# A change to a kernel

A Trainium2 kernel in raw Bass. Each change is traced through the code before it is run; then its result is given, and at the end why.

## The inputs

From the reference program:

~~~python
D_MODEL = 1024
BATCH = 1
SEQ = 512
DEPTH = 1
MLA_HEADS = 8
MLA_Q_LORA = 256
MLA_KV_LORA = 128
MLA_NOPE = 64
MLA_ROPE = 32
MLA_V = 64
MLA_QK = MLA_NOPE + MLA_ROPE
MLA_WIDTH = MLA_HEADS * MLA_V
ROPE_THETA = 10000.0
FOX_HEADS = 8
FOX_HEAD_DIM = 64
FOX_WIDTH = FOX_HEADS * FOX_HEAD_DIM
Q_BLOCK = 128
IN_SPLIT_SIZES = (MLA_Q_LORA, MLA_KV_LORA, MLA_ROPE, FOX_WIDTH, FOX_WIDTH, FOX_WIDTH, FOX_HEADS, D_MODEL, D_MODEL)
IN_COLS = MLA_Q_LORA + MLA_KV_LORA + MLA_ROPE + 3 * FOX_WIDTH + FOX_HEADS + 2 * D_MODEL
N_EXPERTS = 64
N_GROUPS = 8
TOPK_GROUPS = 4
TOP_K = 6
D_EXPERT = 256
D_SHARED = 256
ROUTED_SCALE = 2.5
EXPERT_BLOCK = 128
N_MOD = 6
NORM_EPS = 1e-6
NEG_INF = -1e30
HEAD_DIM = 64
H_NSA = 4
H_DIL = 6
H_SB = 6
DIL_PAIRS = ((128, 1), (512, 4), (2048, 16))
N_DIL_GROUPS = len(DIL_PAIRS)
H_PER_DIL = H_DIL // N_DIL_GROUPS
CMP_LEN = 32
CMP_STRIDE = 16
CMP_HIDDEN = 128
SEL_BLOCK = 64
SEL_TOPK = 16
WIN_NSA = 512
D_FF = 4 * D_MODEL
RMS_EPS = 1e-6
def setup_inputs(seed=0):
    out = dict(first_inputs(seed))
    for name, value in second_inputs(seed + 1).items():
        if name != "x":
            out[name + "_2"] = value
    return out
def setup_inputs(seed=0):
    import zlib
    import numpy as np
    out = dict(_drawn_inputs(seed))
    spreads = {}
    factors = {'g_mix_norm': 3.141,
     'g_q_lat': 8.0,
     'g_kv_lat': 6.682,
     'norm_mix_2': 4.624,
     'norm_mlp_2': 3.387,
     'qk_gain_nsa_2': 8.0,
     'qk_gain_dil_2': 8.0,
     'cmp_pe_2': 2.871}
    for name, (base, spread) in spreads.items():
        noise = np.random.default_rng([zlib.crc32(name.encode()), seed]).standard_normal(out[name].shape)
        drawn = base * np.exp(spread * noise) if base else spread * noise
        out[name] = jnp.asarray(drawn.astype(out[name].dtype))
    for name, factor in factors.items():
        out[name] = (out[name] * factor).astype(out[name].dtype)
    return out
~~~

## The kernel

This version passes the check below. Parts that the changes do not touch are left out, as marked.

~~~python
from contextlib import ExitStack, contextmanager
import concourse.bass as bass
from concourse import mybir
F32 = mybir.dt.float32
BF16 = mybir.dt.bfloat16
I32 = mybir.dt.int32
U32 = mybir.dt.uint32
ACT = mybir.ActivationFunctionType
ALU = mybir.AluOpType
AX = mybir.AxisListType
P = 128
S = 512
NT = S // P
D = 1024
KD = D // P
# ... lines 16 to 22 left out
E = 64
NG = 8
TOPG = 4
TOPK = 6
F = 256
BLOCKS = S * TOPK // P + E
# ... lines 29 to 34 left out
FF = 4 * D
class Chain:
    def __init__(self, eng, sem):
        self.eng, self.sem, self.base, self.n = eng, sem, 0, 0
# ... lines 39 to 42 left out
class Ctx:
    def __init__(self, nc, ctx):
        self.nc, self.ctx, self.stage_sems = nc, ctx, []
    def sem(self, name):
        self.stage_sems.append(self.nc.alloc_semaphore(name))
        return self.stage_sems[-1]
# ... lines 49 to 55 left out
    def sb(self, name, shape, dt=F32, ctx=None):
        return (ctx or self.ctx).enter_context(self.nc.sbuf_tensor(name, shape, dt))
    def dram(self, name, shape, dt=F32):
        return self.nc.dram_tensor(name, shape, dt).ap()
def bcast_rows(row, n):
    return row.broadcast_to([P, n])
def setup_stage(g, io):
    nc = g.nc
    with g.stage() as st:
# ... lines 65 to 76 left out
        NS = 6 * D // 512
# ... lines 78 to 80 left out
        def _(sp):
# ... lines 82 to 88 left out
            sp.dma_start(g.mod[:], bcast_rows(io["b_mod"], 6 * D)).then_inc(s_const, 16)
# ... lines 90 to 92 left out
            with sp.Fori(0, NS // 3 - 1) as i:
                for j in range(3):
                    sp.wait_ge(s_ps, 3 * i + j + 1)
                    sp.dma_start(w[:, j], wmod[:, :, bass.ds((3 * i + j + 3) * 512, 512)]).then_inc(s_w[j], 16)
# ... lines 97 to 101 left out
        def _(dve):
# ... lines 103 to 106 left out
            link(nc.vector.memset(g.ones[:], 1.0))
# ... lines 108 to 110 left out
            with dve.Fori(0, NS // 3) as i:
                for j in range(3):
                    dve.wait_ge(s_ps, 3 * i + j + 1)
                    m = g.mod[:, bass.ds((3 * i + j) * 512, 512)]
# ... lines 115 to 130 left out
def norm_stage(g, name, gain, hT, scale=None, shift=None, h_dram=None, out_x=None):
    nc = g.nc
    with g.stage() as st:
        h = g.x if out_x else g.sb(name + "_h", [P, NT, D], ctx=st)
        junk = g.sb(name + "_junk", [P, NT, D], ctx=st) if out_x else h
        gain_sb = g.sb(name + "_gain", [P, D], ctx=st)
# ... lines 137 to 141 left out
        s_t = g.sem(name + "_turned")
# ... lines 143 to 146 left out
        def _(sp):
            sp.dma_start(gain_sb[:], bcast_rows(gain, D)).then_inc(s_gain, 16)
            if h_dram is not None:
# ... lines 150 to 154 left out
        def _(act):
# ... lines 156 to 160 left out
            if not out_x:
                for t in range(NT):
                    act.wait_ge(s_t, 2 * t + 1)
                    nc.scalar.copy(hT[:, 0:4, t * P:t * P + P], g.ps[:, 2 * t, :].rearrange("p (k q) -> p k q", k=4))
        @block.vector
        def _(dve):
            link = Chain(dve, s_dve)
            dve.wait_ge(s_gain, 16)
            if scale is not None:
                link(nc.vector.scalar_tensor_tensor(gain_sb[:], scale, 1.0, gain_sb[:], ALU.add, ALU.mult))
            dve.wait_ge(s_sq, NT)
            nc.vector.tensor_scalar(stat[:, 1, :], stat[:, 0, :], 1.0 / D, EPS, ALU.mult, ALU.add).then_inc(s_ms, 1)
            dve.wait_ge(s_sq, NT + 1)
            link(nc.vector.reciprocal(stat[:, 1, :], stat[:, 2, :]))
            for t in range(NT):
                ins = nc.vector.scalar_tensor_tensor(h[:, t, :], g.x[:, t, :], stat[:, 1, t:t + 1], gain_sb[:],
                                                     ALU.mult, ALU.mult)
                if shift is not None:
# ... lines 179 to 181 left out
            if not out_x:
                for t in range(NT):
                    dve.wait_ge(s_t, 2 * t + 2)
                    nc.vector.tensor_copy(hT[:, 4:8, t * P:t * P + P],
                                          g.ps[:, 2 * t + 1, :].rearrange("p (k q) -> p k q", k=4))
        if not out_x:
            @block.tensor
            def _(pe):
                for t in range(NT):
                    pe.wait_ge(s_h, t + 1)
                    for half in range(2):
# ... lines 193 to 195 left out
                        tr.then_inc(s_t, 1)
def turn_stage(g, name, rows, width, cols, dram=None):
    nc = g.nc
    n = width // P
    with g.stage() as st:
        s_t = g.sem(name + "_turned")
        s_act = g.sem(name + "_act_evacuated")
        s_dve = g.sem(name + "_dve_evacuated")
        s_st = g.sem(name + "_stored")
        block = st.enter_context(nc.Block())
        if dram is not None:
            @block.sync
            def _(sp):
                for k in range(n):
                    sp.wait_ge((s_act, s_dve)[k % 2], k // 2 + 1)
                    sp.dma_start(dram[k * P:k * P + P, :], cols[:, k, :]).then_inc(s_st, 16)
                sp.wait_ge(s_st, 16 * n)
        @block.tensor
        def _(pe):
            for k in range(n):
# ... lines 216 to 219 left out
                tr.then_inc(s_t, 1)
        @block.scalar
        def _(act):
            for k in range(0, n, 2):
                act.wait_ge(s_t, k + 1)
                nc.scalar.copy(cols[:, k, :], g.ps[:, k % 8, :]).then_inc(s_act, 1)
        @block.vector
        def _(dve):
            for k in range(1, n, 2):
                dve.wait_ge(s_t, k + 1)
                nc.vector.tensor_copy(cols[:, k, :], g.ps[:, k % 8, :]).then_inc(s_dve, 1)
def project1_stage(g, io, hT, t1):
# ... lines 232 to 235 left out
    with g.stage() as st:
# ... lines 237 to 245 left out
        s_st = g.sem("fox_qk_stored")
# ... lines 247 to 268 left out
        def _(sp):
# ... lines 270 to 273 left out
            for side in range(2):
# ... lines 275 to 277 left out
                sp.dma_start(dst, qk[:, side]).then_inc(s_st, 16)
            sp.wait_ge(s_st, 32)
# ... lines 280 to 327 left out
def latent_stage(g, io, t1):
    nc = g.nc
    lat, rope = t1["lat"], t1["rope"]
    with g.stage() as st:
# ... lines 332 to 343 left out
        s_t = g.sem("latent_turned")
# ... lines 345 to 350 left out
        s_st = g.sem("kpe_and_forget_stored")
# ... lines 352 to 359 left out
        def _(sp):
# ... lines 361 to 364 left out
            sp.dma_start(t1["kpe_dram"], kpe[:, 0, :]).then_inc(s_st, 16)
            sp.wait_ge(s_k, 2)
            sp.dma_start(t1["fqa_dram"][:, 0, :], fg[:, 4, :]).then_inc(s_st, 16)
            sp.dma_start(t1["fqa_dram"][:, 1, :], fg[:, 3, :]).then_inc(s_st, 16)
            sp.dma_start(t1["fka_dram"][:, 0, :], fg[:, 3, :]).then_inc(s_st, 16)
            sp.dma_start(t1["fka_dram"][:, 1, :], fg[:, 5, :]).then_inc(s_st, 16)
            sp.wait_ge(s_st, 80)
        @block.scalar
        def _(act):
# ... lines 374 to 380 left out
            nc.scalar.activation(fg[:, 1, :], fg[:, 0, :], ACT.Exp).then_inc(s_acts, 1)
# ... lines 382 to 387 left out
        def _(dve):
# ... lines 389 to 409 left out
            link(nc.vector.scalar_tensor_tensor(fg[:, 0, :], t1["fl"][:], 0.0, fg[:, 2, :], ALU.min, ALU.subtract))
# ... lines 411 to 425 left out
            for k in range(3):
                dve.wait_ge(s_t, k + 1)
                nc.vector.tensor_copy(t1["latT"][:, k, :], g.ps[:, k, :])
        @block.tensor
        def _(pe):
            pe.wait_ge(s_n, NT)
            for k in range(3):
                for t in range(NT):
                    tr = nc.tensor.transpose(g.ps[:, k, t * P:t * P + P], lat[:, t, k * P:k * P + P], g.ident[:])
                tr.then_inc(s_t, 1)
def up_stage(g, io, t1):
    nc = g.nc
    MLA_SCALE = 96 ** -0.5
    with g.stage() as st:
# ... lines 440 to 453 left out
        s_st = g.sem("up_stored")
# ... lines 455 to 459 left out
        def _(sp):
# ... lines 461 to 468 left out
            sp.dma_start(t1["qn_dram"].rearrange("(t p) s -> p t s", p=P), qn[:]).then_inc(s_st, 16)
            sp.wait_ge(s_act, 8)
            sp.dma_start(t1["kn_dram"].rearrange("(t p) s -> p t s", p=P), kn[:]).then_inc(s_st, 16)
            sp.wait_ge(s_rot, 2)
            sp.dma_start(t1["qp_dram"].rearrange("(t p) s -> p t s", p=P), qp[:, :, 0, :]).then_inc(s_st, 16)
            sp.wait_ge(s_st, 48)
# ... lines 475 to 518 left out
def at_least(eng, sem, base, value):
    if not isinstance(base, int) or base + value > 0:
        eng.wait_ge(sem, base + value)
# ... lines 522 to 528 left out
def lagging(base, u, lag, drain):
    if (isinstance(base, int) and base == 0 and u < lag) or (drain and u >= lag):
        return None
    return (u - lag) % 8, u < lag
def fetch_heads(g, eng, heads, q, kk, q_parts, k_parts, s_qk, s_s):
    def fetch(head, j):
        for dst, parts in ((q, q_parts), (kk, k_parts)):
            r = 0
            for src, n, row in parts:
                eng.dma_start(dst[r:r + n, j, :], src[bass.ds(row(head), n), :]).then_inc(s_qk[j], 16)
# ... lines 539 to 545 left out
def attention_stage(g, name, heads, q_parts, k_parts, v, out, mask, stats=None):
# ... lines 547 to 549 left out
    with g.stage() as st:
# ... lines 551 to 554 left out
        stats = g.sb(name + "_stats", [P, 2, 4 * heads], ctx=st) if stats is None else stats
# ... lines 556 to 559 left out
        s_p = g.sem(name + "_probs_ready")
        s_t = g.sem(name + "_turned")
# ... lines 562 to 571 left out
        def _(pe):
            def body(i, base, drain):
                for u in range(8):
                    j, t = u // 4, u % 4
                    n = (t + 1) * P
                    if not drain:
                        if t == 0:
                            pe.wait_ge(s_qk[j], loads * i + loads)
                        at_least(pe, s_m, base, u - 3)
                        at_least(pe, s_p, base, u - 3)
# ... lines 582 to 586 left out
                    if (at := lagging(base, u, LT, drain)) is not None:
                        a = at[0]
                        at_least(pe, s_p, base, u - LT + 1)
                        at_least(pe, s_pt, base, u - LT - 1)
# ... lines 591 to 593 left out
                        tr.then_inc(s_t, 1)
                    if (at := lagging(base, u, LV, drain)) is not None:
                        a, head = at[0], 2 * i + at[0] // 4 - 2 * at[1]
                        at_least(pe, s_pt, base, u - LV + 1)
                        at_least(pe, s_od, base, u - LV - 1)
# ... lines 599 to 604 left out
        def _(act):
            def body(i, base, drain):
                for u in range(8):
                    n = (u % 4 + 1) * P
                    if not drain:
                        at_least(act, s_t, base, u - 3)
                        at_least(act, s_m, base, u + 1)
                        col = bass.ds(8 * i + u, 1)
                        nc.scalar.activation(p[:, u % 4, 0:n], g.ps[:, u % 4, 0:n], ACT.Exp, bias=stats[:, 0, col],
                                             accum_out=stats[:, 1, col]).then_inc(s_p, 1)
                    if (at := lagging(base, u, LT, drain)) is not None:
                        a = at[0]
                        at_least(act, s_t, base, u - LT + 1)
                        at_least(act, s_o, base, u - LT - 3)
# ... lines 619 to 623 left out
        def _(dve):
            def body(i, base, drain):
                for u in range(8):
                    if not drain:
                        at_least(dve, s_s, base, u + 1)
                        nc.vector.tensor_reduce(stats[:, 0, bass.ds(8 * i + u, 1)], g.ps[:, u % 4, 0:(u % 4 + 1) * P],
                                                AX.X, ALU.max, negate=True).then_inc(s_m, 1)
                    if (at := lagging(base, u, LV, drain)) is not None:
                        a, head = at[0], 2 * i + at[0] // 4 - 2 * at[1]
                        at_least(dve, s_p, base, u - LV + 1)
                        nc.vector.reciprocal(rl[:, a:a + 1], stats[:, 1, bass.ds(8 * i + u - LV, 1)]).then_inc(s_rl, 1)
                        at_least(dve, s_rl, base, u - LV + 1)
                        at_least(dve, s_o, base, u - LV + 1)
# ... lines 637 to 639 left out
def merge_stage(g, io, oT, gates, merged):
    nc = g.nc
    with g.stage() as st:
        w = g.sb("wo", [P, 2, 4, D], ctx=st)
# ... lines 644 to 666 left out
        def _(dve):
            link = Chain(dve, s_dve)
            for c in range(8):
                t, n = c // 2, c % 2
                dve.wait_ge(s_ps, c + 1)
                for j in range(2):
                    col = j * D + n * 512
# ... lines 674 to 680 left out
def add_product_stage(g, name, colsT, w_dram, kt, gate=None):
    nc = g.nc
    with g.stage() as st:
        w = g.sb(name + "_w", [P, kt, D], ctx=st)
# ... lines 685 to 702 left out
        def _(dve):
            link = Chain(dve, s_dve)
            for c in range(8):
# ... lines 706 to 708 left out
                if gate is None:
# ... lines 710 to 722 left out
def block1_mixer(g, io, dbg):
    nc = g.nc
    with ExitStack() as a:
        fq, fk = g.dram("fq_T", [HW, S]), g.dram("fk_T", [HW, S])
        fqa, fka = g.dram("fq_extra", [H1, 2, S]), g.dram("fk_extra", [H1, 2, S])
        qn, kn, qp, kpe = (g.dram(n, [r, S]) for n, r in (("qn_T", HW), ("kn_T", HW), ("qp_T", H1 * ROPE), ("kpe_T", ROPE)))
        t1 = {"fq_dram": fq, "fk_dram": fk, "fqa_dram": fqa, "fka_dram": fka, "qn_dram": qn, "kn_dram": kn,
              "qp_dram": qp, "kpe_dram": kpe}
        gates = t1["gates"] = g.sb("gates", [P, NT, 2 * D], ctx=a)
        with ExitStack() as b:
            t1["v_fox"] = g.sb("v_fox", [P, NT, HW], ctx=b)
            t1["v_mla"] = g.sb("v_mla", [P, NT, HW], ctx=b)
            with ExitStack() as c:
# ... lines 736 to 738 left out
                with ExitStack() as d:
                    hT = g.sb("h1T", [P, KD, S], ctx=d)
                    norm_stage(g, "mix1", io["g_mix_norm"], hT, scale=g.mod[:, D:2 * D], shift=g.mod[:, 0:D])
# ... lines 742 to 749 left out
            attention_stage(g, "mla", H1, [(qn, NOPE, lambda h: h * NOPE), (qp, ROPE, lambda h: h * ROPE)],
                            [(kn, NOPE, lambda h: h * NOPE), (kpe, ROPE, lambda h: h * 0)],
                            lambda b, h: t1["v_mla"][:, b, bass.ds(h * DH, DH)],
                            lambda t, h: o[:, t, bass.ds(h * DH, DH)], causal)
            fqa2, fka2 = fqa.rearrange("h r s -> (h r) s"), fka.rearrange("h r s -> (h r) s")
            attention_stage(g, "fox", H1, [(fq, DH, lambda h: h * DH), (fqa2, 2, lambda h: h * 2)],
                            [(fk, DH, lambda h: h * DH), (fka2, 2, lambda h: h * 2)],
                            lambda b, h: t1["v_fox"][:, b, bass.ds(h * DH, DH)],
                            lambda t, h: o[:, t, bass.ds(h * DH + HW, DH)], causal)
# ... lines 759 to 764 left out
            turn_stage(g, "mergeturn", merged, D, oT)
            add_product_stage(g, "out1", oT, io["w_out"][0], KD, gate=g.mod[:, 2 * D:3 * D])
def shared_stage(g, io, hT, acc):
    nc = g.nc
    with g.stage() as st:
        wg = g.sb("shg", [P, KD, F], ctx=st)
        wu = g.sb("shu", [P, KD, F], ctx=st)
        wd = g.sb("shd", [P, 2, D], ctx=st)
# ... lines 773 to 820 left out
def route_stage(g, io, hT, r):
    nc = g.nc
    with g.stage() as st:
# ... lines 824 to 834 left out
        oh = g.sb("onehot", [P, NT, TOPK, E], ctx=st)
        tmp = g.sb("route_tmp", [P, TOPK, E], ctx=st)
# ... lines 837 to 841 left out
        asg = g.sb("assignment_ids", [P, NT, TOPK], I32, ctx=st)
        lists = g.sb("row_lists", [P, BLOCKS + 4], I32, ctx=st)
        rb = g.sb("row_blocks", [BLOCKS + 4, P], I32, ctx=st)
        rbf = g.sb("row_blocks_f", [BLOCKS + 4, P], ctx=st)
# ... lines 846 to 858 left out
        NB = BLOCKS + 4
        @block.sync
        def _(sp):
# ... lines 862 to 870 left out
            sp.wait_ge(s_scat, 16 * NT * TOPK)
# ... lines 872 to 874 left out
        def _(pool):
# ... lines 876 to 878 left out
            for t in range(NT):
                for k in range(TOPK):
                    pool.indirect_dma_start(
                        r["row_asg"], bass.IndirectOffsetOnAxis(ap=r["dest"][:, t, k:k + 1], axis=0),
                        asg[:, t, k:k + 1], None).then_inc(s_scat, 16)
        @block.tensor
        def _(pe):
# ... lines 886 to 892 left out
            for t in range(NT):
                for b in range(t + 1):
                    mm = nc.tensor.matmul(g.ps[:, 4 + t, 0:E], g.tri[:] if b == t else g.ones[:], A[:, b, :],
                                          start=b == 0, stop=b == t)
                mm.then_inc(s_ps, 1)
            for b in range(NT):
                mm = nc.tensor.matmul(g.ps[:, 0, 0:E], g.ones[:], A[:, b, :], start=b == 0, stop=b == NT - 1)
# ... lines 900 to 908 left out
        def _(dve):
# ... lines 910 to 941 left out
            for t in range(NT):
                for k in range(TOPK):
# ... lines 944 to 947 left out
            v.memset(cnt[:, 4, :], 1.0).then_inc(s_A, 1)
            for t in range(NT):
                link(v.tensor_tensor(tmp[:], oh[:, t], sc[:, t, :].unsqueeze(1).broadcast_to([P, TOPK, E]), ALU.mult))
                link(v.tensor_reduce(r["gate"][:, t, :], tmp[:], AX.X, ALU.add))
                link(v.tensor_reduce(gsum[:, 0, t:t + 1], r["gate"][:, t, :], AX.X, ALU.add))
                link(v.reciprocal(gsum[:, 1, t:t + 1], gsum[:, 0, t:t + 1]))
                link(v.tensor_scalar(r["gate"][:, t, :], r["gate"][:, t, :], gsum[:, 1, t:t + 1], ROUTED_SCALE,
                                     ALU.mult, ALU.mult))
            dve.wait_ge(s_ps, 2 * NT + 1)
            link(v.tensor_copy(cnt[:, 0, :], g.ps[:, 0, 0:E]))
            link(v.tensor_scalar(cnt[:, 1, :], cnt[:, 0, :], 0.0, None, ALU.is_gt))
            for j in range(1, NT):
                link(v.scalar_tensor_tensor(cnt[:, 1, :], cnt[:, 0, :], float(P * j), cnt[:, 1, :], ALU.is_gt, ALU.add))
            link(v.tensor_tensor_scan(cnt[:, 2, :], cnt[:, 4, :], cnt[:, 1, :], 0.0, ALU.mult, ALU.add))
            link(v.tensor_tensor(cnt[:, 3, :], cnt[:, 2, :], cnt[:, 1, :], ALU.subtract))
            link(v.tensor_scalar(cnt[:, 3, :], cnt[:, 3, :], float(P), None, ALU.mult))
            for t in range(NT):
                link(v.tensor_tensor(row[:, t, :], g.ps[:, 4 + t, 0:E], cnt[:, 3, :], ALU.add))
                link(v.tensor_tensor(tmp[:], oh[:, t], row[:, t, :].unsqueeze(1).broadcast_to([P, TOPK, E]), ALU.mult))
                link(v.tensor_reduce(gf[:, t, 0:TOPK], tmp[:], AX.X, ALU.add))
                link(v.tensor_copy(r["dest"][:, t, :], gf[:, t, 0:TOPK]))
            v.tensor_copy(r["n_col"][:], cnt[:, 2, E - 1:E]).then_inc(s_dest, 1)
            link(v.tensor_scalar(be[:, 0:E], cnt[:, 2, :], g.iota[:, P:P + 1], None, ALU.is_le))
            link(v.tensor_reduce(be[:, E:E + 1], be[:, 0:E], AX.X, ALU.add))
            link(v.tensor_scalar(be[:, E:E + 1], be[:, E:E + 1], float(E - 1), None, ALU.min))
            v.tensor_copy(r["be_col"][:], be[:, E:E + 1]).then_inc(s_be, 1)
            dve.wait_ge(s_rb, 16)
            v.tensor_copy(rbf[:], rb[:]).then_inc(s_rbf, 1)
# ... lines 976 to 982 stand in the diff
    STEPS = BLOCKS + 4
    with g.stage() as st:
        wgu = g.sb("wgu", [P, R, KD, 2 * F], ctx=st)
        wd = g.sb("wd", [P, R, 2, D], ctx=st)
        idx = g.sb("row_index", [P, 2], I32, ctx=st)
        oidx = g.sb("out_index", [P, 2], U32, ctx=st)
        xg = g.sb("xg", [P, 2, D], ctx=st)
        xT = g.sb("xgT", [P, 2, KD, P], ctx=st)
        sg = g.sb("exp_sig", [P, F], ctx=st)
        h = g.sb("exp_h", [P, F], ctx=st)
        hT = g.sb("exp_hT", [P, 2, 2, P], ctx=st)
        y = g.sb("exp_y", [P, 2, D], ctx=st)
        s_w = [g.sem(f"expert_weights_loaded{i}") for i in range(R)]
# ... lines 996 to 1001 stand in the diff
        s_xd = g.sem("rows_turned_dve_copied")
        s_gu = g.sem("gate_up_ready")
        s_sg = g.sem("expert_sigmoid_ready")
        s_g = g.sem("expert_gate_ready")
        s_h = g.sem("expert_hidden_ready")
        s_ht = g.sem("hidden_turned")
        s_hc = g.sem("hidden_turned_copied")
        s_dn = g.sem("down_ready")
        s_ya = g.sem("y_act_copied")
        s_yd = g.sem("y_dve_copied")
        s_st = [g.sem(f"y_stored{i}") for i in range(2)]
        wg_d = io["w_exp_gate"][0].rearrange("e (k p) f -> e p k f", p=P)
        wu_d = io["w_exp_up"][0].rearrange("e (k p) f -> e p k f", p=P)
        wd_d = io["w_exp_down"][0].rearrange("e (k p) n -> e p k n", p=P)
        block = st.enter_context(nc.Block())
        def steps(eng, body, first_only=None):
            for u in range(R):
                body(u, u, True)
            with eng.Fori(1, STEPS // R) as i:
                for u in range(R):
                    body(R * i + u, u, False, i)
        def used_blocks(eng):
            return eng.value_load(r["n_col"][0:1, 0:1], min_val=24, max_val=BLOCKS)
        @block.sync
        def _(sp):
            used = used_blocks(sp)
            def fetch(b, u):
                e = sp.value_load(r["be_row"][0:1, bass.ds(b, 1)], min_val=0, max_val=E - 1)
                sp.dma_start(wgu[:, u, :, 0:F], wg_d[bass.ds(e, 1)].rearrange("a p k f -> p (a k) f")).then_inc(s_w[u], 16)
                sp.dma_start(wgu[:, u, :, F:2 * F], wu_d[bass.ds(e, 1)].rearrange("a p k f -> p (a k) f")).then_inc(s_w[u], 16)
                sp.dma_start(wd[:, u], wd_d[bass.ds(e, 1)].rearrange("a p k n -> p (a k) n")).then_inc(s_w[u], 16)
            def body(b, u, first, i=0):
                if first:
                    fetch(b, u)
                    return
                with sp.If(b < used):
                    sp.wait_ge(s_dn, b - 3)
                    fetch(b, u)
            steps(sp, body)
        @block.gpsimd
        def _(pool):
            used = used_blocks(pool)
            def gather(b, u, first, i=0):
                if not (first and u < 2):
                    pool.wait_ge(s_xt, b - 1)
                nc.gpsimd.tensor_copy(idx[:, u % 2:u % 2 + 1], r["row_tok"][:, bass.ds(b, 1)]).then_inc(s_i, 1)
# ... lines 1048 to 1054 stand in the diff
                nc.gpsimd.tensor_copy(oidx[:, u % 2:u % 2 + 1], r["row_asg_cols"][:, bass.ds(b - 4, 1)]).then_inc(s_oi, 1)
# ... lines 1056 to 1062 stand in the diff
                    return
                with pool.If(b < used + 4):
# ... lines 1065 to 1070 stand in the diff
        @block.tensor
        def _(pe):
            used = used_blocks(pe)
            def turn_rows(b, u, i, first):
                pe.wait_ge(s_x[u % 2], 32 * i + 16 * (u // 2) + 16)
                if not (first and u == 0):
                    pe.wait_ge(s_xa, b)
                    pe.wait_ge(s_xd, b)
                for k in range(KD):
                    tr = nc.tensor.transpose(g.ps[:, k // 4, (k % 4) * P:(k % 4) * P + P],
                                             xg[:, u % 2, k * P:k * P + P], g.ident[:])
                tr.then_inc(s_xt, 1)
            def down(b, u, first):
                o = (u - 1) % R
                pe.wait_ge(s_hc, b)
                if not (first and u == 1):
                    pe.wait_ge(s_ya, b - 1)
                    pe.wait_ge(s_yd, b - 1)
                for n in range(2):
                    for k in range(2):
                        mm = nc.tensor.matmul(g.ps[:, 5 + n, :], hT[:, o % 2, k, :], wd[:, o, k, n * 512:n * 512 + 512],
                                              start=k == 0, stop=k == 1)
                mm.then_inc(s_dn, 1)
            def step(b, u, first, i):
                pe.wait_ge(s_w[u], 48 * i + 48)
                pe.wait_ge(s_xa, b + 1)
                pe.wait_ge(s_xd, b + 1)
                if not (first and u < 2):
                    pe.wait_ge(s_h, b - 1)
# ... lines 1100 to 1122 left out
        def _(act):
# ... lines 1124 to 1127 left out
            def copy_y(b, u, first, i):
                o = (u - 1) % 2
                act.wait_ge(s_dn, b)
                if not (first and u < 3):
                    act.wait_ge(s_st[o], 32 * i + 16 * ((u - 3) // 2) + 16)
# ... lines 1133 to 1155 left out
        def _(dve):
# ... lines 1157 to 1160 left out
            def copy_y(b, u, first, i):
                o = (u - 1) % 2
                dve.wait_ge(s_dn, b)
                if not (first and u < 3):
                    dve.wait_ge(s_st[o], 32 * i + 16 * ((u - 3) // 2) + 16)
# ... lines 1166 to 1188 left out
def combine_stage(g, r, acc, gate_f):
    nc = g.nc
    with g.stage() as st:
        yk = g.sb("yk", [P, 3, NT, D], ctx=st)
        s_y = [g.sem(f"y_loaded{i}") for i in range(3)]
        s_used = g.sem("y_added")
        s_dve = g.sem("combine_dve_steps")
        block = st.enter_context(nc.Block())
        @block.sync
        def _(sp):
            for k in range(TOPK):
                if k >= 3:
                    sp.wait_ge(s_used, 4 * (k - 2))
                sp.dma_start(yk[:, k % 3], r["y"][k * S:k * S + S, :].rearrange("(t p) d -> p t d", p=P)).then_inc(s_y[k % 3], 16)
        @block.vector
        def _(dve):
            link = Chain(dve, s_dve)
            for k in range(TOPK):
                dve.wait_ge(s_y[k % 3], 16 * (k // 3) + 16)
                for t in range(NT):
                    if k:
                        dve.wait_ge(s_used, 4 * (k - 1) + t + 1)
                    nc.vector.scalar_tensor_tensor(acc[:, t, :], yk[:, k % 3, t, :], r["gate"][:, t, k:k + 1],
                                                   acc[:, t, :], ALU.mult, ALU.add).then_inc(s_used, 1)
            for t in range(NT):
                dve.wait_ge(s_used, 4 * (TOPK - 1) + t + 1)
                link(nc.vector.tensor_tensor(acc[:, t, :], acc[:, t, :], gate_f, ALU.mult))
                nc.vector.tensor_tensor(g.x[:, t, :], g.x[:, t, :], acc[:, t, :], ALU.add)
def moe(g, io, dbg):
# ... lines 1218 to 1224 stand in the diff
             "row_asg_cols": g.sb("row_asg_cols", [P, BLOCKS + 4], U32, ctx=a),
             "row_tok": g.sb("row_tok", [P, BLOCKS + 4], I32, ctx=a)}
        acc = g.sb("moe_acc", [P, NT, D], ctx=a)
        with ExitStack() as b:
            hT = g.sb("h2T", [P, KD, S], ctx=b)
            norm_stage(g, "ffn1", io["g_ffn_norm"], hT, scale=g.mod[:, 4 * D:5 * D], shift=g.mod[:, 3 * D:4 * D],
                       h_dram=r["h"])
            shared_stage(g, io, hT, acc)
            route_stage(g, io, hT, r)
        expert_stage(g, io, r)
        combine_stage(g, r, acc, g.mod[:, 5 * D:6 * D])
def project2_stage(g, io, hT, p2):
    nc = g.nc
    w_in = io["w_in_2"][0].rearrange("(k p) n -> p k n", p=P)
    slabs = [(c, min(512, W2 - c)) for c in range(0, W2, 512)]
    with g.stage() as st:
        w = g.sb("win2", [P, 3, KD, 512], ctx=st)
        s_w = [g.sem(f"win2_loaded{i}") for i in range(3)]
        s_ps = g.sem("proj2_ready")
        s_act = g.sem("proj2_act_evacuated")
        s_dve = g.sem("proj2_dve_evacuated")
        block = st.enter_context(nc.Block())
        @block.sync
        def _(sp):
            for s, (c, width) in enumerate(slabs):
                if s >= 3:
                    sp.wait_ge(s_ps, 4 * (s - 2))
                sp.dma_start(w[:, s % 3, :, 0:width], w_in[:, :, c:c + width]).then_inc(s_w[s % 3], 16)
# ... lines 1253 to 1328 left out
def compressed_stage(g, io, kvT, qT, o_c):
# ... lines 1330 to 1332 left out
    with g.stage() as st:
# ... lines 1334 to 1362 left out
        s_x = g.sem("cmp_exponentials_ready")
        s_p = g.sem("cmp_probs_ready")
        s_t = g.sem("cmp_turned")
# ... lines 1366 to 1382 left out
        def _(pe):
# ... lines 1384 to 1399 left out
            pe.wait_ge(s_p, 1)
            for b in range(4):
                for i in range(4 * b, 4 * b + 4):
                    tr = nc.tensor.transpose(g.ps[0:N, b, (i % 4) * P:(i % 4) * P + P], p[:, i, :], g.ident[:])
                tr.then_inc(s_t, 1)
# ... lines 1405 to 1412 left out
        def _(act):
# ... lines 1414 to 1418 left out
            nc.scalar.activation(p[:], p[:], ACT.Exp).then_inc(s_x, 1)
            for b in range(4):
                act.wait_ge(s_t, b + 1)
                nc.scalar.copy(pT[:, 4 * b:4 * b + 4, :], g.ps[0:N, b, :].rearrange("p (i q) -> p i q", q=P)).then_inc(s_tc, 1)
        @block.vector
        def _(dve):
# ... lines 1425 to 1443 left out
            link(v.tensor_tensor(kc[:, 2, :], kc[:, 1, :], kc[:, 1, :], ALU.mult))
            link(v.tensor_reduce(ms[:, 0:1], kc[:, 2, :], AX.X, ALU.add))
            v.tensor_scalar(ms[:, 1:2], ms[:, 0:1], 1.0 / DH, EPS, ALU.mult, ALU.add).then_inc(s_ms, 1)
            dve.wait_ge(s_rt, 1)
            link(v.reciprocal(ms[:, 3:4], ms[:, 2:3]))
            v.scalar_tensor_tensor(kc[:, 0, :], kc[:, 1, :], ms[:, 3:4], gain[:], ALU.mult, ALU.mult).then_inc(s_kn, 1)
            dve.wait_ge(s_kt, 1)
            v.tensor_copy(kcT[0:DH, 0:N], g.ps[0:DH, 4, 0:N]).then_inc(s_kc, 1)
            dve.wait_ge(s_s, 1)
            for h in range(H_NSA):
                ins = v.tensor_tensor(p[:, 4 * h:4 * h + 4, :], g.ps[:, 5, 4 * h * N:4 * (h + 1) * N].rearrange("p (i n) -> p i n", n=N),
                                      mk[:, 1, :, 0:N], ALU.add)
            link(ins)
            link(v.tensor_reduce(m[:, 0, :], p[:], AX.X, ALU.max))
            v.tensor_tensor(p[:], p[:], m[:, 0, :].unsqueeze(2).broadcast_to([P, 16, N]), ALU.subtract).then_inc(s_e, 1)
            dve.wait_ge(s_x, 1)
            for h in range(H_NSA):
                ins = v.tensor_tensor(p[:, 4 * h:4 * h + 4, :], p[:, 4 * h:4 * h + 4, :], mk[:, 0, :, 0:N], ALU.mult)
            link(ins)
            link(v.tensor_reduce(m[:, 1, :], p[:], AX.X, ALU.add))
            link(v.tensor_scalar(m[:, 1, :], m[:, 1, :], 1e-30, None, ALU.max))
            link(v.reciprocal(m[:, 2, :], m[:, 1, :]))
            v.tensor_tensor(p[:], p[:], m[:, 2, :].unsqueeze(2).broadcast_to([P, 16, N]), ALU.mult).then_inc(s_p, 1)
            for b in range(2):
                dve.wait_ge(s_o, b + 1)
                v.tensor_copy(o_c[:, 8 * b:8 * b + 8, :], g.ps[:, 6 + b, :].rearrange("p (i d) -> p i d", d=DH))
def stick_stage(g, heads, q_parts, k_parts, v, out, mask):
    nc = g.nc
    LT, LV = 3, 5
# ... lines 1473 to 1481 stand in the diff
        s_qk = [g.sem(f"sb_qk_loaded{i}") for i in range(2)]
        s_s = g.sem("sb_scores_ready")
        s_ab = g.sem("sb_abs_ready")
        s_ex = g.sem("sb_exp_ready")
        s_ln = g.sem("sb_log_ready")
        s_sp = g.sem("sb_softplus_ready")
        s_su = g.sem("sb_sums_ready")
        s_x = g.sem("sb_exponents_ready")
        s_p = g.sem("sb_weights_ready")
        s_t = g.sem("sb_turned")
        s_pt = g.sem("sb_turned_copied")
        s_o = g.sem("sb_values_ready")
        s_od = g.sem("sb_out_done")
        s_one = g.sem("sb_ones_ready")
        loads = 16 * (len(q_parts) + len(k_parts))
        block = st.enter_context(nc.Block())
        @block.sync
        def _(sp):
            fetch_heads(g, sp, heads, q, kk, q_parts, k_parts, s_qk, s_s)
        @block.tensor
        def _(pe):
            def body(i, base, drain):
                for u in range(8):
                    j, t = u // 4, u % 4
                    n = (t + 1) * P
                    if not drain:
                        if t == 0:
                            pe.wait_ge(s_qk[j], loads * i + loads)
                        at_least(pe, s_ab, base, u - 3)
                        at_least(pe, s_x, base, u - 3)
                        mk, first = mask(i, t)
                        nc.tensor.matmul(g.ps[:, u % 4, 0:n], q[:, j, t * P:t * P + P], kk[:, j, 0:n],
                                         start=True, stop=False)
                        nc.tensor.matmul(g.ps[:, u % 4, first:n], g.identb[:], mk,
                                         start=False, stop=True).then_inc(s_s, 1)
                    if (at := lagging(base, u, LT, drain)) is not None:
                        a = at[0]
                        at_least(pe, s_p, base, u - LT + 1)
                        at_least(pe, s_pt, base, u - LT - 1)
                        for b in range(a % 4 + 1):
                            tr = nc.tensor.transpose(g.ps[:, 4 + a % 2, b * P:b * P + P], p[:, a % 4, b * P:b * P + P],
                                                     g.ident[:])
                        tr.then_inc(s_t, 1)
                    if (at := lagging(base, u, LV, drain)) is not None:
                        a, head = at[0], 2 * i + at[0] // 4 - 2 * at[1]
                        at_least(pe, s_pt, base, u - LV + 1)
                        at_least(pe, s_od, base, u - LV - 1)
                        for b in range(a % 4 + 1):
                            mm = nc.tensor.matmul(g.ps[:, 6 + a % 2, 0:DH], pt[:, a % 4, b, :], v(b, head),
                                                  start=b == 0, stop=b == a % 4)
                        mm.then_inc(s_o, 1)
            turns(pe, heads, body)
# ... lines 1534 to 1555 stand in the diff
            nc.vector.memset(ones[:], 1.0).then_inc(s_one, 1)
            dve.wait_ge(s_one, 1)
# ... lines 1558 to 1574 stand in the diff
                        at_least(dve, s_o, base, u - LT - 3)
                        nc.vector.tensor_copy(pt[:, a % 4, 0:a % 4 + 1, :],
                                              g.ps[:, 4 + a % 2, 0:(a % 4 + 1) * P].rearrange("p (b s) -> p b s", s=P)
                                              ).then_inc(s_pt, 1)
                    if (at := lagging(base, u, LV, drain)) is not None:
# ... lines 1580 to 1585 stand in the diff
    with g.stage() as st:
        lse = g.sb("lse", [P, 24], ctx=st)
        tmp = g.sb("gated", [P, 2, H_NSA, DH], ctx=st)
        al = g.sb("alpha", [P, 3, 8], ctx=st)
        mx = g.sb("lse_max", [P, 3, 8], ctx=st)
        s_ln = g.sem("log_sums_ready")
        s_e = g.sem("lse_exponents_ready")
        s_x = g.sem("lse_exponentials_ready")
        s_dve = g.sem("gather_dve_steps")
        block = st.enter_context(nc.Block())
        @block.scalar
        def _(act):
            nc.scalar.activation(lse[:], stats[:, 1, :], ACT.Ln).then_inc(s_ln, 1)
            act.wait_ge(s_e, 1)
            nc.scalar.activation(al[:], al[:], ACT.Exp).then_inc(s_x, 1)
        @block.vector
        def _(dve):
            link = Chain(dve, s_dve)
            v = nc.vector
            dve.wait_ge(s_ln, 1)
            link(v.tensor_tensor(lse[:], lse[:], stats[:, 0, :], ALU.subtract))
            link(v.tensor_tensor(mx[:, 0, :], lse[:, 0:8], lse[:, 8:16], ALU.max))
            link(v.tensor_tensor(mx[:, 0, :], mx[:, 0, :], lse[:, 16:24], ALU.max))
            v.tensor_tensor(al[:], lse[:].rearrange("p (g a) -> p g a", a=8), mx[:, 0:1, :].broadcast_to([P, 3, 8]),
                            ALU.subtract).then_inc(s_e, 1)
            for t in range(NT):
                gt = gates[:, t, :].rearrange("p (h b) -> p h b", b=3)
                c3 = cat[:, t, 0:256].rearrange("p (h d) -> p h d", d=DH)
                branches = [o_c[:].rearrange("p (h t) d -> p t h d", t=NT)[:, t]]
# ... lines 1615 to 1622 left out
            dve.wait_ge(s_x, 1)
# ... lines 1624 to 1637 left out
def mlp_up_stage(g, io, hT, u):
# ... lines 1639 to 1641 left out
    with g.stage() as st:
# ... lines 1643 to 1649 left out
        def _(sp):
            for j in range(2):
                sp.dma_start(w[:, j], w_up[:, :, j * 512:j * 512 + 512]).then_inc(s_w[j], 16)
            with sp.Fori(1, NS // 2) as i:
                for j in range(2):
                    sp.wait_ge(s_ps, 8 * i - 4 + 4 * j)
                    sp.dma_start(w[:, j], w_up[:, :, bass.ds((2 * i + j) * 512, 512)]).then_inc(s_w[j], 16)
        @block.tensor
        def _(pe):
            def body(i, base):
                for j in range(2):
                    pe.wait_ge(s_w[j], 16 * i + 16)
                    for m in range(4):
                        c = 4 * j + m
                        at_least(pe, s_sq, base, c - 7)
# ... lines 1665 to 1672 left out
        def _(act):
            with act.Fori(0, NS // 2) as i:
                for c in range(8):
                    act.wait_ge(s_ps, 8 * i + c + 1)
                    dst = u[:, bass.ds(8 * i + c, 1), :].rearrange("p a s -> p (a s)")
                    nc.scalar.activation(dst, g.ps[:, c, :], ACT.Relu).then_inc(s_re, 1)
        @block.vector
        def _(dve):
            with dve.Fori(0, NS // 2) as i:
                for c in range(8):
                    dve.wait_ge(s_re, 8 * i + c + 1)
                    dst = u[:, bass.ds(8 * i + c, 1), :].rearrange("p a s -> p (a s)")
                    nc.vector.tensor_tensor(dst, dst, dst, ALU.mult).then_inc(s_sq, 1)
def mlp_down_stage(g, io, u, out):
# ... lines 1687 to 1689 left out
    with g.stage() as st:
# ... lines 1691 to 1693 left out
        s_x = g.sem("x_ready")
# ... lines 1695 to 1698 left out
        def _(sp):
# ... lines 1700 to 1704 left out
            for n in range(2):
                sp.wait_ge(s_x, NT * n + NT)
# ... lines 1707 to 1719 left out
        def _(dve):
            for n in range(2):
                for t in range(NT):
                    dve.wait_ge(s_ps, NT * (4 * n + 3) + t + 1)
                    xs = g.x[:, t, n * 512:n * 512 + 512]
                    nc.vector.tensor_tensor(xs, g.ps[:, 4 * n + t, :], xs, ALU.add).then_inc(s_x, 1)
def block2(g, io, dbg, out):
    colsT = g.dram("heads_T", [N_COLS * DH, S])
    with ExitStack() as a:
# ... lines 1729 to 1735 left out
        with ExitStack() as b:
            cols = g.sb("cols2", [P, N_COLS // 2, S], ctx=b)
            with ExitStack() as c:
                qk = g.sb("qk2", [P, NT, N_COLS * DH], ctx=c)
                heads2_stage(g, io, p2, qk, gates)
                turn_stage(g, "heads2", qk, N_COLS * DH, cols, dram=colsT)
# ... lines 1742 to 1749 left out
        for j, (nm, kh) in enumerate((("sel", K_SEL), ("win", K_WIN))):
            attention_stage(g, nm, H_NSA, [(colsT, DH, lambda h: (h + Q_NSA) * DH), (aq, 2, lambda h: (h + H_DIL) * 2)],
                            [(colsT, DH, lambda h, kh=kh: h * 0 + kh * DH), (ak, 2, lambda h: h * 0)],
                            lambda b, h, j=j: p2[:, b, C2_KV + (3 + 2 * j) * DH:C2_KV + (4 + 2 * j) * DH],
                            lambda t, h, j=j: o_nsa[:, t, bass.ds(h * DH + 256 * j, DH)], causal)
        attention_stage(g, "dil", H_DIL, [(colsT, DH, lambda h: (h + Q_DIL) * DH), (aq, 2, lambda h: h * 2)],
                        [(colsT, DH, lambda h: (h + K_DIL) * DH), (ak, 2, lambda h: h * 0)],
                        lambda b, h: p2[:, b, bass.ds(h * DH + C2_B + 768, DH)],
                        lambda t, h: o_dil[:, t, bass.ds(h * DH, DH)],
                        lambda i, t: (g.mask[:, bass.ds(i + 2, 1), 384 - t * P:512].rearrange("p a s -> p (a s)"), 0),
                        stats=stats)
        stick_stage(g, H_SB, [(colsT, DH, lambda h: (h + Q_SB) * DH)], [(colsT, DH, lambda h: (h + K_SB) * DH)],
                    lambda b, h: p2[:, b, bass.ds(h * DH + C2_C + 768, DH)],
                    lambda t, h: cat[:, t, bass.ds(h * DH + 384, DH)],
# ... lines 1764 to 1780 left out
def build(nc, io, out, dbg={}, upto=9):
    with ExitStack() as ctx:
        g = Ctx(nc, ctx)
        g.ps = ctx.enter_context(nc.psum_tensor("ps", [P, 8, 512], F32))
        g.x = g.sb("x", [P, NT, D])
# ... lines 1786 to 1788 left out
        g.ones = g.sb("ones", [P, P])
# ... lines 1790 to 1792 left out
        with ExitStack() as b1:
            g.mod = g.sb("mod", [P, 6 * D], ctx=b1)
# ... lines 1795 to 1812 left out
def constants():
# ... lines 1814 to 1818 left out
    mask = np.stack([np.where(m, 0, NEG) for m in keep], axis=1).astype(f)
    freq = np.power(f(10000.0), -(np.arange(16, dtype=f) / f(16)))
    rope = np.stack([freq[np.arange(P) % 16], np.where(np.arange(P) % 32 < 16, -1, 1)], axis=1).astype(f)
    iota = np.concatenate([np.broadcast_to(np.arange(P), (P, P)), np.arange(P)[:, None] + P * np.arange(8)[None]], axis=1).astype(f)
    slopes = np.exp2(f(-8.0) * np.arange(1, 11, dtype=f) / f(10)).astype(f)
    t = np.arange(S, dtype=f)
    alibi_q = np.stack([-slopes[:, None] * t, np.broadcast_to(slopes[:, None], (10, S))], axis=1).astype(f)
    alibi_k = np.stack([np.ones(S), t]).astype(f)
    ends = 16 * np.arange(32) + 31
    alibi_c = np.stack([np.ones(32), ends]).astype(f)
    tok = np.arange(S).reshape(NT, P).T[:, :, None]
    seen = ((tok >= ends) & (np.arange(32) < N_CMP))
    cmp_mask = np.stack([seen.astype(f), np.where(seen, 0, NEG).astype(f)], axis=1)
    return {"const_ident": np.eye(P, dtype=f), "const_tri": np.triu(np.ones((P, P), f), 1), "const_mask": mask,
            "const_rope": rope, "const_iota": iota, "const_alibi_q": alibi_q.reshape(20, S), "const_alibi_k": alibi_k,
            "const_alibi_c": alibi_c, "const_cmp_mask": cmp_mask.astype(f),
            "const_assignments": (np.arange(TOPK * S, dtype=np.int32).reshape(TOPK, NT, P).transpose(2, 1, 0)).copy(),
            "const_pad_rows": TOPK * S + np.arange((BLOCKS + 4) * P, dtype=np.int32)[:, None]}
def kernel(**inputs):
# ... lines 1838 to 1846 left out
    out = nc.dram_tensor("out_0", (S, D), F32, kind="ExternalOutput").ap()
    build(nc, io, out)
    r = _run(nc, [arrays], core_ids=[0])
    return r.results[0]["out_0"].reshape(1, S, D)
~~~

## The check

Each version is built for the chip and then run in the instruction-level simulator with its race detector on. The run must end, and the outputs must be finite and agree with the reference within bounds. A version can fail by a data race, a semaphore race, a deadlock, NaN or inf, wrong values, a read of memory that it has not written, or a refusal by the build. The simulator fills memory that was never written with NaN and refuses most reads of bytes that still belong to an earlier tile.

## Change 1, to the kernel above

~~~diff
--- before.py
+++ after.py
@@ -976,7 +976,9 @@
             dve.wait_ge(s_ps, 2 * NT + 2)
             link(v.tensor_copy(lists[:], g.ps[:, 1, 0:NB]))
             v.tensor_copy(r["row_asg_cols"][:], lists[:])
-            v.tensor_scalar(r["row_tok"][:], lists[:], S - 1, None, ALU.bitwise_and)
+            link(v.tensor_scalar(r["row_tok"][:], lists[:], S - 1, None, ALU.bitwise_and))
+            link(v.tensor_scalar(lists[:], lists[:], float(TOPK * S), 4096.0, ALU.is_ge, ALU.mult))
+            v.tensor_tensor(r["row_tok"][:], r["row_tok"][:], lists[:], ALU.add)
 def expert_stage(g, io, r):
     nc = g.nc
     R = 4
@@ -996,6 +998,7 @@
         s_i = g.sem("row_index_ready")
         s_oi = g.sem("out_index_ready")
         s_seen = g.sem("index_seen")
+        s_zero = g.sem("row_buffers_zeroed")
         s_x = [g.sem(f"rows_gathered{i}") for i in range(2)]
         s_xt = g.sem("rows_turned")
         s_xa = g.sem("rows_turned_act_copied")
@@ -1048,7 +1051,8 @@
                 pool.wait_ge(s_i, b + 1)
                 pool.sem_inc(s_seen, 1)
                 pool.indirect_dma_start(xg[:, u % 2, :], None, r["h"],
-                                        bass.IndirectOffsetOnAxis(ap=idx[:, u % 2:u % 2 + 1], axis=0)).then_inc(s_x[u % 2], 16)
+                                        bass.IndirectOffsetOnAxis(ap=idx[:, u % 2:u % 2 + 1], axis=0),
+                                        bounds_check=S - 1, oob_is_err=False).then_inc(s_x[u % 2], 16)
             def scatter(b, u):
                 pool.wait_ge(s_ya, b - 3)
                 pool.wait_ge(s_yd, b - 3)
@@ -1056,7 +1060,8 @@
                 pool.wait_ge(s_oi, b - 3)
                 pool.sem_inc(s_seen, 1)
                 pool.indirect_dma_start(r["y"], bass.IndirectOffsetOnAxis(ap=oidx[:, u % 2:u % 2 + 1], axis=0),
-                                        y[:, u % 2, :], None).then_inc(s_st[u % 2], 16)
+                                        y[:, u % 2, :], None, bounds_check=TOPK * S - 1,
+                                        oob_is_err=False).then_inc(s_st[u % 2], 16)
             def body(b, u, first, i=0):
                 if first:
                     gather(b, u, first, i)
@@ -1065,6 +1070,8 @@
                     scatter(b, u)
                 with pool.If(b < used + 1):
                     gather(b, u, first, i)
+            nc.gpsimd.memset(xg[:], 0.0).then_inc(s_zero, 1)
+            pool.wait_ge(s_zero, 1)
             steps(pool, body)
             pool.wait_ge(s_st[0], ((used + 1) >> 1) * 16)
             pool.wait_ge(s_st[1], (used >> 1) * 16)
@@ -1218,7 +1225,7 @@
     with ExitStack() as a:
         r = {"row_asg": g.dram("row_assignments", [(BLOCKS + 4) * P, 1], I32), "be_dram": g.dram("be_d", [BLOCKS + 4, 1], I32),
              "n_dram": g.dram("n_d", [1, 1], I32), "h": g.dram("h2_rows", [S, D]),
-             "y": g.dram("y_rows", [TOPK * S + (BLOCKS + 4) * P, D]),
+             "y": g.dram("y_rows", [TOPK * S, D]),
              "be_row": g.sb("be_row", [1, BLOCKS + 4], I32, ctx=a), "be_col": g.sb("be_col", [P, 1], I32, ctx=a),
              "n_col": g.sb("n_col", [P, 1], I32, ctx=a), "gate": g.sb("gate6", [P, NT, TOPK], ctx=a),
              "dest": g.sb("dest6", [P, NT, TOPK], U32, ctx=a),
@@ -1473,9 +1480,9 @@
     with g.stage() as st:
         q = g.sb("sb_q", [DH, 2, S], ctx=st)
         kk = g.sb("sb_k", [DH, 2, S], ctx=st)
-        la = g.sb("sb_log", [P, 2, S], ctx=st)
+        la = g.sb("sb_log", [P, 4, S], ctx=st)
         sp_ = g.sb("sb_softplus", [P, 2, S], ctx=st)
-        su = g.sb("sb_sums", [P, 2, S], ctx=st)
+        su = g.sb("sb_sums", [P, 4, S], ctx=st)
         ones = g.sb("sb_ones", [P, S], ctx=st)
         p = g.sb("sb_p", [P, 4, S], ctx=st)
         pt = g.sb("sb_pt", [P, 4, NT, P], ctx=st)
@@ -1534,22 +1541,26 @@
         @block.scalar
         def _(act):
             def body(i, base, drain):
-                for u in range(8):
-                    if not drain:
-                        z, l = g.ps[:, u % 4, 0:(u % 4 + 1) * P], la[:, u % 2, 0:(u % 4 + 1) * P]
+                if drain:
+                    return
+                for first in (0, 4):
+                    places = range(first, first + 4)
+                    for u in places:
+                        z, l = g.ps[:, u % 4, 0:(u % 4 + 1) * P], la[:, u % 4, 0:(u % 4 + 1) * P]
                         at_least(act, s_s, base, u + 1)
-                        at_least(act, s_sp, base, u - 1)
+                        at_least(act, s_sp, base, u - 3)
                         nc.scalar.activation(l, z, ACT.Abs).then_inc(s_ab, 1)
                         at_least(act, s_ab, base, u + 1)
                         nc.scalar.activation(l, l, ACT.Exp, scale=-1.0).then_inc(s_ex, 1)
+                    for u in places:
+                        l = la[:, u % 4, 0:(u % 4 + 1) * P]
                         at_least(act, s_ex, base, u + 1)
                         nc.scalar.activation(l, l, ACT.Ln, bias=1.0).then_inc(s_ln, 1)
-                    if (at := lagging(base, u, 1, drain)) is not None:
-                        a = at[0]
-                        n = (a % 4 + 1) * P
-                        at_least(act, s_x, base, u)
-                        at_least(act, s_t, base, u - 4)
-                        nc.scalar.activation(p[:, a % 4, 0:n], su[:, a % 2, 0:n], ACT.Exp).then_inc(s_p, 1)
+                    for u in places:
+                        n = (u % 4 + 1) * P
+                        at_least(act, s_x, base, u + 1)
+                        at_least(act, s_t, base, u - 3)
+                        nc.scalar.activation(p[:, u % 4, 0:n], su[:, u % 4, 0:n], ACT.Exp).then_inc(s_p, 1)
             turns(act, heads, body)
         @block.vector
         def _(dve):
@@ -1558,17 +1569,6 @@
             def body(i, base, drain):
                 for u in range(8):
                     n = (u % 4 + 1) * P
-                    if not drain:
-                        z = g.ps[:, u % 4, 0:n]
-                        s, c = sp_[:, u % 2, 0:n], su[:, u % 2, 0:n]
-                        at_least(dve, s_ln, base, u + 1)
-                        nc.vector.scalar_tensor_tensor(s, z, 0.0, la[:, u % 2, 0:n], ALU.max, ALU.add).then_inc(s_sp, 1)
-                        at_least(dve, s_sp, base, u + 1)
-                        at_least(dve, s_p, base, u - 1)
-                        nc.vector.tensor_tensor_scan(c[:, ::-1], ones[:, 0:n], s[:, ::-1], 0.0, ALU.mult,
-                                                     ALU.add).then_inc(s_su, 1)
-                        at_least(dve, s_su, base, u + 1)
-                        nc.vector.tensor_tensor(c, z, c, ALU.subtract).then_inc(s_x, 1)
                     if (at := lagging(base, u, LT, drain)) is not None:
                         a = at[0]
                         at_least(dve, s_t, base, u - LT + 1)
@@ -1580,6 +1580,17 @@
                         a, head = at[0], 2 * i + at[0] // 4 - 2 * at[1]
                         at_least(dve, s_o, base, u - LV + 1)
                         nc.vector.tensor_copy(out(a % 4, head), g.ps[:, 6 + a % 2, 0:DH]).then_inc(s_od, 1)
+                    if not drain:
+                        z = g.ps[:, u % 4, 0:n]
+                        s, c = sp_[:, u % 2, 0:n], su[:, u % 4, 0:n]
+                        at_least(dve, s_ln, base, u + 1)
+                        nc.vector.scalar_tensor_tensor(s, z, 0.0, la[:, u % 4, 0:n], ALU.max, ALU.add).then_inc(s_sp, 1)
+                        at_least(dve, s_sp, base, u + 1)
+                        at_least(dve, s_p, base, u - 3)
+                        nc.vector.tensor_tensor_scan(c[:, ::-1], ones[:, 0:n], s[:, ::-1], 0.0, ALU.mult,
+                                                     ALU.add).then_inc(s_su, 1)
+                        at_least(dve, s_su, base, u + 1)
+                        nc.vector.tensor_tensor(c, z, c, ALU.subtract).then_inc(s_x, 1)
             turns(dve, heads, body)
 def gather_heads_stage(g, o_c, o_nsa, o_dil, stats, gates, cat):
     nc = g.nc
~~~

### Trace

1. The hunks in order.
 - route_stage tail: `row_tok` gains 4096 where the row id is at least `TOPK * S`; `lists` is overwritten in place.
 - expert_stage: new semaphore `s_zero`.
 - Gather: `bounds_check=S - 1, oob_is_err=False`.
 - Scatter: `bounds_check=TOPK * S - 1`, also not an error.
 - Pool: `memset(xg[:], 0.0)`, then a wait on `s_zero`.
 - moe: DRAM `y` shrinks to `[TOPK * S, D]`.
 - stick_stage: `la` and `su` go from 2 to 4 slots; ACT works in groups of four; the DVE score work moves after the lagged copies.

2. Route arithmetic. S=512, TOPK=6, so TOPK*S=3072. BLOCKS=3072/128+64=88 and NB=92. Pad ids run from 3072 to 3072+11775=14847, all exact in fp32. A real id 1000 gives 1000&511=488, is_ge 0, so 488. A pad id 3100 gives 28, is_ge 1 times 4096, so 4124. The output dtype is I32 and the values are whole. All operands are SBUF tiles, legal for VectorE.

3. Is the in-place write of `lists` ordered after the unlinked `v.tensor_copy(r["row_asg_cols"][:], lists[:])` and after the AND? The AND is linked. VectorE's queue is strict FIFO by the Trainium skill's PSUM page, and the copy stands before the AND. The body of `Chain.__call__` is left out, but its use in compressed_stage (four `p` writes, `link(ins)` on the last, then a read of all `p`) needs the same meaning. The final add reads `row_tok` and `lists`, both from linked writers. Its consumer lies in the next stage, after the block.

4. Gather. Pad indices are at least 4096, above 511, so those rows are skipped and keep the old bytes of `xg`. Are these ever unwritten? `memset(xg[:], 0.0)` covers `[P, 2, D]`, both slots, and `pool.wait_ge(s_zero, 1)` stands before `steps`, so every gather is issued after it. PE reads `xg` only after `s_x`, which a gather raises. Slot reuse is held by `pool.wait_ge(s_xt, b - 1)`, transposes of block b-2. Skipped rows hold zeros or an earlier block's finite rows.

5. Do the counts on `s_x` and `s_st` change? Each DMA still has one `.then_inc(..., 16)`, and the final waits count blocks. The skill does not say what a DMA with skipped rows posts; no printed line shows a smaller count. A block may be wholly pad: `b < used + 1` gathers block `used`, which skips 128 rows. This is the one point that rests on the DMA form itself.

6. Scatter. Real ids 0..3071 pass the bound 3071; pads from 3072 up are skipped, so nothing reaches past the shortened `y`. combine_stage reads `r["y"][k * S:k * S + S, :]` for k=0..5, rows 0..3071. Each id is placed once by the `s_scat` scatter, so each row is written once. `oidx` is still copied from `row_asg_cols`, taken before `lists` was overwritten; step 3 closes that.

7. stick_stage slots. `la[u%4]`: Abs of u waits `s_sp` at u-3, the count after the DVE read of u-4. `su[u%4]`: the scan waits `s_p` at u-3, after the ACT read of u-4. `p[u%4]`: Exp waits `s_t` at u-3, after the transposes of u-4. `sp_` keeps two slots, and its readers and writers are both DVE with `s_su` waited between. ACT's in-place chain waits `s_ab`, then `s_ex`.

8. PSUM banks 0..3: the scores matmul of u waits `s_ab` and `s_x` at u-3, so Abs and both DVE reads of u-4 are over. DVE reads `z` after `s_ln`, later than Abs of that unit. Banks 4..7 keep their `s_pt` and `s_od` waits, so no two engines share a bank at once.

9. Deadlock, first trip. ACT needs scores 0..3 before any weight. PE at u=3 issues scores 3, then asks `s_p>=1` for transposes 0. DVE does units 0,1,2 (`s_x`=3), then at u=3 first waits `s_t>=1`. ACT after Ln 3 does Exp 0 on `s_x>=1`, PE turns unit 0, and DVE copies it and finishes unit 3 (`s_x`=4). ACT then completes weights 0..3. PE u=4 issues scores 4 and transposes 1; u=5 scores 5, transposes 2 and values 0; u=6 asks `s_pt>=2`.

10. Does DVE u=4 reach that copy? The turned copy of unit 1 now stands before unit 4's wait on `s_ln>=5`, so `s_pt`=2. PE u=6 finishes and u=7 issues scores 7 (`s_x>=4` met). Then `s_s`=8 frees ACT's second group, with `s_sp>=4` satisfied. Transposes 4 want `s_p>=5` and `s_pt>=3`: DVE finishes unit 4 on `s_ln>=5`, then copies unit 2 at u=5.

11. Middle trip, base 8. PE 8 needs `s_x>=5`, `s_p>=6`, `s_pt>=4`, `s_od>=2`: DVE 5 and 6 give them. PE 10 needs `s_p>=8`, `s_pt>=6`, `s_od>=4`. DVE 8 performs the copy of unit 5 (`s_t>=6` from PE 8) and the output of unit 3 (`s_o>=4` from PE 8) before waiting on `s_ln>=9`. PE 11 then issues scores 11 on `s_x>=8`, so `s_s`=12 and ACT's third group runs. Transposes 8 at PE 11 want `s_pt>=7`: DVE 9 copies unit 6 after unit 8, whose Ln needs only the 12 scores already issued. The cycle stays open.

12. Drain. heads=6 gives units 0..23 in three trips. ACT writes weights 20..23 within the third trip, so its early return leaves none owed. DVE 23 copies unit 20, turned at PE 23. PE's drain turns 21..23 on `s_p>=22..24`, all supplied; DVE's drain still runs its lagged copies. The body of `turns` is left out, but an empty drain removes only ACT work done earlier.

13. Space: `la` and `su` add 4 KiB each per partition in a stage whose other tiles are small; no total can be formed from the printed lines, and growth is small. The shared-stage `xg` is unchanged in size. One more semaphore in expert_stage comes out of the 256 on the core, of which some are reserved.

14. Weighing: no race, cycle or unwritten byte was found. The riskiest access is the PE read of skipped `xg` rows, closed by `nc.gpsimd.memset(xg[:], 0.0)` with `pool.wait_ge(s_zero, 1)`; next is the DVE/PE/ACT ring, closed by the lagged copies standing before the `s_ln` wait. The remaining doubt is the completion count of DMAs that skip rows. The version is expected to pass.

Verdict before the run: it passes the check (chance of passing: 86 in 100).

### Result

The version passed the check.

## Why change 1 passed

A near version deadlocked:

~~~text
DeadlockException: Deadlock detected!
simulate(): machine quiescent with 10 timeline(s) still parked — deadlock:
  Core 0: PE waits for DVE, DVE waits for ACT, ACT waits for PE.
  The program has branches, so an instruction said to be still to come may never run.
  Core 0: PE is stuck at I-8373 (Matmult, kernel.py:1537): sb_out_done (Sem113) is 3 and must be >= 4. DVE I-8815 (TensorCopy, kernel.py:1593) would add 1, but comes 6 instructions after I-8804, where DVE is stuck; 12 more instructions would add to it.
[cut]
~~~

From that version to this one:

~~~diff
--- before.py
+++ after.py
@@ -1577,4 +1577,8 @@
                                               g.ps[:, 4 + a % 2, 0:(a % 4 + 1) * P].rearrange("p (b s) -> p b s", s=P)
                                               ).then_inc(s_pt, 1)
+                    if (at := lagging(base, u, LV, drain)) is not None:
+                        a, head = at[0], 2 * i + at[0] // 4 - 2 * at[1]
+                        at_least(dve, s_o, base, u - LV + 1)
+                        nc.vector.tensor_copy(out(a % 4, head), g.ps[:, 6 + a % 2, 0:DH]).then_inc(s_od, 1)
                     if not drain:
                         z = g.ps[:, u % 4, 0:n]
@@ -1588,8 +1592,4 @@
                         at_least(dve, s_su, base, u + 1)
                         nc.vector.tensor_tensor(c, z, c, ALU.subtract).then_inc(s_x, 1)
-                    if (at := lagging(base, u, LV, drain)) is not None:
-                        a, head = at[0], 2 * i + at[0] // 4 - 2 * at[1]
-                        at_least(dve, s_o, base, u - LV + 1)
-                        nc.vector.tensor_copy(out(a % 4, head), g.ps[:, 6 + a % 2, 0:DH]).then_inc(s_od, 1)
             turns(dve, heads, body)
 def gather_heads_stage(g, o_c, o_nsa, o_dil, stats, gates, cat):
~~~

The change could most easily have broken in `stick_stage`'s ring of waits. ACT now handles four units at a time, so Ln of unit 8 comes only after Abs and Exp of units 8 to 11, and Abs 11 needs the scores of unit 11 (`s_s` >= 12).

PE reaches scores 11 only after its place 10. There the values of unit 5 wait by `at_least(pe, s_od, base, u - LV - 1)` for `s_od` >= 4, the output copy of unit 3. DVE makes that copy at place 8.

In this version `nc.vector.tensor_copy(out(a % 4, head), ...)` stands before `at_least(dve, s_ln, base, u + 1)`. It needs only `s_o` >= 4, which PE gives at place 8, so PE goes on to scores 11.

The near version differs only in putting that copy after the score work. Its message shows PE stuck with `sb_out_done` at 3, needing 4. DVE I-8815 would add 1 but comes 6 instructions after I-8804, where DVE is stuck. I-8804 is likely unit 8's wait on `s_ln` >= 9. ACT waits for PE, which closes the cycle.

The deciding rule comes from the code and the message: a copy that PE needs before it can issue its later scores must not queue behind a wait that needs those scores.

The trace in hindsight. Step 11 decided it: it places the output of unit 3 at DVE 8 before the wait on `s_ln>=9`, exactly what the near version lacks.

Step 11 is false in "DVE 5 and 6 give them": `s_p` is raised by ACT, `s_x` = 5 comes at DVE 4, and `s_pt` = 4 and `s_od` = 2 both come at DVE 6. Step 13 is false in "shared-stage `xg`": `xg` belongs to `expert_stage`.

The pass settles the space left unsummed in step 13 and, for the simulator only, step 5's doubt about completion counts of DMAs that skip rows. Step 3 rested on the left-out body of `Chain`, step 12 on that of `turns`; a chip run is not run.

To carry over. When one engine of a software pipeline is regrouped to handle several units at a time, check at a middle trip that each lagged copy which another engine needs before it can issue its later units stands before the wait that now needs those units.
